# A change to a kernel

A Trainium2 kernel in Tile for eight cores. Each change is traced through the code before it is run; then its result is given, and at the end why.

## The inputs

From the reference program:

~~~python
D_MODEL = 1024
BATCH = 1
SEQ = 1024
DEPTH = 1
HEAD_DIM = 64
N_HEADS_A = 8
N_HEADS_B = 8
N_KV_B = 2
GQA_GROUP = N_HEADS_B // N_KV_B
D_A = N_HEADS_A * HEAD_DIM
D_B = N_HEADS_B * HEAD_DIM
D_KV_B = N_KV_B * HEAD_DIM
D_MIX = D_A + D_B
SPLITS = (D_A, 2 * D_A, 3 * D_A, 4 * D_A, 4 * D_A + D_B, 4 * D_A + D_B + D_KV_B, 4 * D_A + D_B + 2 * D_KV_B)
D_IN = 4 * D_A + 2 * D_B + 2 * D_KV_B
DIL_PATTERNS = ((128, 1), (512, 4), (2048, 16))
BLOCK = 128
GRID_W = 64
ROPE_THETA = 10000.0
N_BUCKETS = 32
MAX_DISTANCE = 1024
PLE_DIM = 256
EPS = 1e-6
NEG_INF = -1e30
kernel_name = "hybrid_dilated_gqa2drope_encoder_layer"
_drawn_inputs = setup_float32
def setup_float32(seed: int = 0) -> dict:
    key = jax.random.key(0)
    ks = jax.random.split(key, 13)
    f32 = jnp.float32
    x = jax.random.normal(ks[0], (BATCH, SEQ, D_MODEL), f32)
    p = jax.random.normal(ks[1], (DEPTH, BATCH, SEQ, PLE_DIM), f32)
    ln_g = 1.0 + 0.02 * jax.random.normal(ks[2], (DEPTH, D_MODEL), f32)
    w_in = jax.random.normal(ks[3], (DEPTH, D_MODEL, D_IN), f32) * D_MODEL ** -0.5
    qn_a = 1.0 + 0.02 * jax.random.normal(ks[4], (DEPTH, HEAD_DIM), f32)
    kn_a = 1.0 + 0.02 * jax.random.normal(ks[5], (DEPTH, HEAD_DIM), f32)
    qn_b = 1.0 + 0.02 * jax.random.normal(ks[6], (DEPTH, HEAD_DIM), f32)
    kn_b = 1.0 + 0.02 * jax.random.normal(ks[7], (DEPTH, HEAD_DIM), f32)
    w_out = jax.random.normal(ks[8], (DEPTH, D_MIX, D_MODEL), f32) * D_MIX ** -0.5
    w_ple = jax.random.normal(ks[9], (DEPTH, PLE_DIM, D_MODEL), f32) * PLE_DIM ** -0.5
    w_pgate = jax.random.normal(ks[10], (DEPTH, D_MODEL, D_MODEL), f32) * D_MODEL ** -0.5
    rel_bias = 0.5 * jax.random.normal(ks[11], (N_BUCKETS, N_HEADS_A), f32)
    return {"x": x, "p": p, "ln_g": ln_g, "w_in": w_in, "qn_a": qn_a, "kn_a": kn_a,
            "qn_b": qn_b, "kn_b": kn_b, "w_out": w_out, "w_ple": w_ple,
            "w_pgate": w_pgate, "rel_bias": rel_bias}
def setup_float32(seed=0):
    import zlib
    import numpy as np
    out = dict(_drawn_inputs(seed))
    spreads = {}
    factors = {'ln_g': 8.0,
     'qn_a': 8.0,
     'kn_a': 8.0,
     'qn_b': 8.0,
     'kn_b': 8.0,
     'rel_bias': 2.916,
     'p': 3.567,
     'w_ple': 3.582,
     'w_pgate': 5.101}
    for name, (base, spread) in spreads.items():
        noise = np.random.default_rng([zlib.crc32(name.encode()), seed]).standard_normal(out[name].shape)
        drawn = base * np.exp(spread * noise) if base else spread * noise
        out[name] = __import__('jax').numpy.asarray(drawn.astype(out[name].dtype))
    for name, factor in factors.items():
        out[name] = (out[name] * factor).astype(out[name].dtype)
    return out
def setup_inputs():
    return {k: jnp.asarray(v).astype(jnp.bfloat16) for k, v in setup_float32(0).items()}
~~~

## The kernel

This version passes the check below.

~~~python
import math
import numpy as np
from concourse import mybir, bass
from concourse.kernels.custom_comms.mesh import tile_mesh_alltoall_device
from concourse.libnrt import PhysicalAddress, get_dma_mask_from_physical
from concourse.replica_groups import logical_to_physical_core_id
F = mybir.ActivationFunctionType
A = mybir.AluOpType
X = mybir.AxisListType
ET = mybir.EngineType
BF = mybir.dt.bfloat16
FH = mybir.dt.float16
F32 = mybir.dt.float32
CORES = ("core_a", "core_b", "hbm")
EPS = 1e-6
MASK = -60000.0
GROUPS = [list(range(8))]
def input_shard_spec():
    return {"rel_bias": (None, CORES)}
def _bucket(rel):
    n = np.abs(rel)
    nf = np.maximum(n, 8).astype(np.float32)
    large = 8 + (np.log(nf / np.float32(8)) / np.float32(math.log(1024 / 8)) * np.float32(8)).astype(np.int32)
    large = np.minimum(large, 15)
    return np.where(rel > 0, 16, 0) + np.where(n < 8, n, large)
def _bias_const():
    o = np.zeros((33, 2, 512), np.float32)
    i = np.arange(512) - 255
    for s in range(2):
        d = i
        if s % 2 == 0:
            c = (np.abs(d) <= 64).astype(int)
        else:
            c = (np.abs(d) <= 64).astype(int) + (d % 4 == 0)
            d = 4 * d
        o[_bucket(d), s, np.arange(512)] = 1.0
        o[32, s] = np.where(c > 0, np.log(np.maximum(c, 1)), MASK)
    return o.reshape(33, 1024).astype(np.float16)
def _rope_const():
    n = 16
    inv = (10000.0 ** (-np.arange(n, dtype=np.float32) / n)).astype(np.float32)
    t = np.arange(1024)
    ang = np.concatenate([(t // 64)[:, None] * inv, (t % 64)[:, None] * inv], -1).astype(np.float32)
    out = np.stack([np.cos(ang), np.sin(ang)], 1)
    return out.reshape(8, 128, 2, 32).transpose(1, 2, 0, 3).reshape(128, 512).astype(np.float16)
def kernel(tc, ins, outs):
    nc = tc.nc
    x = ins["x"][0]
    w = ins["w_in"][0]
    V, S, G, T = nc.vector, nc.scalar, nc.gpsimd, nc.tensor
    eye = np.eye(128, dtype=np.float32)
    ident_c = nc.inline_tensor(np.concatenate([eye, eye[::-1]], 1).astype(np.float16), name="ident_c")
    rope_c = nc.inline_tensor(_rope_const(), name="rope_c")
    bias_c = nc.inline_tensor(_bias_const(), name="bias_c")
    bvec_d = nc.dram_tensor("bvec_d", [2, 512], FH)
    m_d = nc.dram_tensor("m_d", [1024], F32)
    v_d = nc.dram_tensor("v_d", [1024, 65], FH)
    with tc.sbuf_pool(name="cst", bufs=1) as cst, tc.sbuf_pool(name="wk", bufs=2) as wk, tc.sbuf_pool(name="wk3", bufs=3) as wk3, \
            tc.psum_pool(name="pA", bufs=3) as pA, tc.psum_pool(name="pS", bufs=2) as pS, \
            tc.manual_schedule(engines={ET.PE, ET.Activation, ET.DVE, ET.SP}):
        def big():
            return pA.tile([128, 1024], F32, name="a")
        dum = cst.tile([1, 2], F32, name="dum")
        V.memset(dum[:], 1.0)
        S.activation(dum[:, 0:1], dum[:, 0:1], F.Sqrt)
        idj = cst.tile([128, 256], FH, name="idj")
        ident, anti = idj[:, 0:128], idj[:, 128:256]
        gl = cst.tile([8, 128], BF, name="gl")
        xT = cst.tile([128, 8, 1024], BF, name="xT")
        wraw = cst.tile([128, 8, 8, 64], BF, name="wraw")
        wv = w.rearrange("(k p) n -> p k n", p=128)
        def load_sets(eng, k, sets, me):
            for st in sets:
                first, hop, n, dst = ((me * 64, 512, 4, slice(0, 7, 2)), (me * 64 + 2048, 768, 2, slice(1, 8, 6)),
                                      (me // 4 * 64 + 2560, 128, 2, slice(3, 6, 2)))[st]
                src = wv[:, k, bass.ds(first, 64)]
                src = bass.AP(src.tensor, src.offset, [list(src.ap[0]), [hop, n], [1, 64]])
                eng.dma_start(out=wraw[:, k, dst, :], in_=src)
        def load_cols(eng, ks, js, me):
            offs = [me * 64, me * 64 + 2048, me * 64 + 512, me // 4 * 64 + 2560,
                    me * 64 + 1024, me // 4 * 64 + 2688, me * 64 + 1536, me * 64 + 2816]
            for j in js:
                eng.dma_start(out=wraw[:, ks, j, :], in_=wv[:, ks, bass.ds(offs[j], 64)])
        def load_x(eng, k):
            eng.dma_start_transpose(out=xT[:, k, :], in_=x[:, k * 128:(k + 1) * 128])
        load_x(nc.sync, 0)
        S.dma_start(out=idj[:], in_=ident_c[:])
        S.dma_start(out=gl[:], in_=ins["ln_g"][0].rearrange("(k p) -> k p", p=128))
        rbb = cst.tile([32, 1], BF, name="rbb")
        S.dma_start(out=rbb[:], in_=ins["rel_bias"][:, :])
        bias_s = cst.tile([33, 1024], FH, name="bias_s")
        S.dma_start(out=bias_s[:], in_=bias_c[:])
        gbc = cst.tile([128, 2, 64], BF, name="gbc")
        S.dma_start(out=gbc[:, 0, :], in_=ins["qn_b"][0:1, :].broadcast_to([128, 64]))
        S.dma_start(out=gbc[:, 1, :], in_=ins["kn_b"][0:1, :].broadcast_to([128, 64]))
        mg_ = nc.gpsimd.partition_id()
        pid = nc.sync.partition_id()
        for k in range(6):
            load_sets(G, k, (1, 2), mg_)
        load_cols(G, slice(6, 8), range(1, 8, 2), mg_)
        for k in range(4):
            load_sets(nc.sync, k, (0,), pid)
            if k in (1, 2):
                load_x(nc.sync, k)
        load_x(nc.sync, 3)
        load_sets(nc.sync, 4, (0,), pid)
        load_x(nc.sync, 4)
        load_sets(nc.sync, 5, (0,), pid)
        load_x(nc.sync, 5)
        load_cols(nc.sync, slice(6, 8), range(0, 8, 2), pid)
        for k in range(6, 8):
            load_x(nc.sync, k)
        rope = cst.tile([128, 2, 8, 32], FH, name="rope")
        nc.sync.dma_start(out=rope[:].rearrange("p a b c -> p (a b c)"), in_=rope_c[:])
        ga2 = cst.tile([64, 2], BF, name="ga2")
        nc.sync.dma_start(out=ga2[:, 0:1], in_=ins["qn_a"][0:1, :].rearrange("a d -> d a"))
        nc.sync.dma_start(out=ga2[:, 1:2], in_=ins["kn_a"][0:1, :].rearrange("a d -> d a"))
        wz = cst.tile([128, 512], BF, name="wz")
        V.memset(wz[:], 0.0)
        ones = cst.tile([128, 1], BF, name="ones")
        V.memset(ones[:], 1.0)
        rb = cst.tile([33, 1], FH, name="rb")
        V.memset(rb[:], 1.0)
        warm0 = big()
        def heat(n, warm=None):
            warm = warm if warm is not None else warm0
            for _ in range(n):
                T.matmul(warm[:, 0:512], wz[:, 0:128], wz[:], start=True, stop=True)
        V.tensor_copy(rb[0:32, :], rbb[:])
        identb = cst.tile([128, 128], BF, name="identb")
        V.tensor_copy(identb[:], ident)
        lg = cst.tile([128, 8], F32, name="lg")
        heat(7)
        lgp = pS.tile([128, 8], BF, name="s")
        T.transpose(lgp[:], gl[:], identb[0:8, 0:8])
        V.tensor_copy(lg[:], lgp[:])
        heat(2)
        brow = cst.tile([1, 1024], FH, name="brow")
        bps = []
        for j in range(2):
            bps.append(pS.tile([1, 512], F32, name="s"))
            T.matmul(bps[j][:], rb[:], bias_s[:, j * 512:(j + 1) * 512], start=True, stop=True)
        qA = cst.tile([128, 1024], FH, name="qA")
        kA = cst.tile([128, 1024], FH, name="kA")
        qB = cst.tile([128, 1024], FH, name="qB")
        kB = cst.tile([128, 1024], FH, name="kB")
        vg = cst.tile([128, 8, 2, 130], FH, name="vg")
        for t in (qA, kA):
            G.memset(t[64:128, :], 0.0)
        for t in (qB, kB):
            G.memset(t[0:64, :], 0.0)
        G.memset(vg[:, :, :, 64:65], 2.0)
        gsc = cst.tile([128, 2, 64], F32, name="gsc")
        G.tensor_scalar(gsc[:, 0, :], gbc[:, 0, :], 0.125, None, A.mult)
        G.tensor_copy(gsc[:, 1, :], gbc[:, 1, :])
        gsw = cst.tile([128, 2, 64], F32, name="gsw")
        gv = gsc[:].rearrange("p a (b c) -> p (a b) c", c=2)
        gw = gsw[:].rearrange("p a (b c) -> p (a b) c", c=2)
        G.tensor_scalar(gw[:, :, 0:1], gv[:, :, 1:2], -1.0, None, A.mult)
        G.tensor_copy(gw[:, :, 1:2], gv[:, :, 0:1])
        RC = cst.tile([128, 8, 2, 64], FH, name="RC")
        RS = cst.tile([128, 8, 2, 64], FH, name="RS")
        for dst, tb, gg in ((RC, 0, gsc), (RS, 1, gsw)):
            for j in range(2):
                d = dst[:, :, j, :].rearrange("p t (d c) -> p t d c", c=2)
                g1 = gg[:, j:j + 1, :].rearrange("p o (d c) -> p o d c", c=2)
                G.tensor_tensor(d, rope[:, tb].unsqueeze(3).broadcast_to([128, 8, 32, 2]), g1.broadcast_to([128, 8, 32, 2]), A.mult)
        wt = cst.tile([128, 8, 512], FH, name="wt")
        epx = cst.tile([128, 4, 2], F32, name="epx")
        rx = cst.tile([128, 8], F32, name="rx")
        rt = cst.tile([128, 4, 8], F32, name="rt")
        ssq = cst.tile([128, 8, 4], F32, name="ssq")
        qk = cst.tile([128, 8, 4, 64], FH, name="qk")
        gA = cst.tile([64, 1], F32, name="gA")
        pj = [None] * 8
        bigs = []
        def pj_pair(t):
            b = big()
            bigs.append(b[:])
            pj[2 * t], pj[2 * t + 1] = b[:, 0:512], b[:, 512:1024]
        def proj(i, k):
            T.matmul(pj[i], xT[:, k, i * 128:(i + 1) * 128], wt[:, k, :], start=(k == 0), stop=(k == 7))
        for t in range(3):
            pj_pair(t)
        sacc = cst.tile([128, 1024], BF, name="sacc")
        sqx = []
        def wscale(*ks):
            for k in ks:
                V.tensor_scalar(wt[:, k, :], wraw[:, k].rearrange("p a b -> p (a b)"), lg[:, k:k + 1], None, A.mult)
        def xsquare(k):
            sqx.append(wk3.tile([128, 1024], BF, name="sqx"))
            S.activation(sqx[k][:], xT[:, k, :], F.Square)
        def xsum(k):
            V.tensor_tensor(sacc[:], sqx[0][:] if k == 1 else sacc[:], sqx[k][:], A.add)
        def step(k):
            xsquare(k)
            for i in range(6):
                proj(i, k)
        wscale(0)
        for j in range(2):
            V.tensor_copy(brow[:, j * 512:(j + 1) * 512], bps[j][:])
        wscale(1)
        p6 = pS.tile([128, 512], F32, name="s")
        pj[6] = p6[:]
        step(0)
        step(1)
        proj(6, 0)
        proj(6, 1)
        wscale(2, 3)
        xsum(1)
        step(2)
        xsum(2)
        step(3)
        wscale(4)
        xsum(3)
        step(4)
        wscale(5)
        xsum(4)
        proj(6, 2)
        step(5)
        wscale(6, 7)
        xsum(5)
        proj(6, 3)
        for k in (6, 7):
            step(k)
            xsum(k)
        def s1(t):
            sq = wk.tile([128, 2, 256], F32, name="sq")
            S.activation(sq[:], bigs[t].rearrange("p (u c) -> p u c", u=2)[:, :, 0:256], F.Square)
            return sq
        def s2(t, sq):
            V.tensor_reduce(ssq[:, 2 * t:2 * t + 2, :], sq[:].rearrange("p u (h d) -> p u h d", d=64), X.X, A.add)
        def s12(i):
            sq = wk.tile([128, 2, 256], F32, name="sq")
            S.activation(sq[:, 0, :], pj[i][:, 0:256], F.Square)
            return lambda: V.tensor_reduce(ssq[:, i, :], sq[:, 0, :].rearrange("p (h d) -> p h d", d=64), X.X, A.add)
        rtf = rt[:].rearrange("p t c -> p (t c)")
        epf = epx[:].rearrange("p t u -> p (t u)")
        def rt_eps(a, b):
            V.scalar_tensor_tensor(rtf[:, 4 * a:4 * b].rearrange("p (i h) -> p i h", h=4), ssq[:, a:b, :], 1.0 / 64,
                                   epf[:, a:b].unsqueeze(2).broadcast_to([128, b - a, 4]), A.mult, A.add)
        def rt_sqrt(a, b):
            S.activation(rtf[:, 4 * a:4 * b], rtf[:, 4 * a:4 * b], F.Sqrt)
        def rt_recip(a, b):
            V.reciprocal(rtf[:, 4 * a:4 * b], rtf[:, 4 * a:4 * b])
        def s3(t):
            sl = slice(2 * t, 2 * t + 2)
            fac = rt[:, t, :].rearrange("p (u h) -> p u h", u=2).unsqueeze(3).broadcast_to([128, 2, 4, 64])
            V.tensor_tensor(qk[:, sl], bigs[t].rearrange("p (u c) -> p u c", u=2)[:, :, 0:256].rearrange("p u (h d) -> p u h d", d=64), fac, A.mult)
            rope_b(t)
        def s3h(i):
            V.tensor_tensor(qk[:, i], pj[i][:, 0:256].rearrange("p (h d) -> p h d", d=64),
                            rtf[:, 4 * i:4 * i + 4].unsqueeze(2).broadcast_to([128, 4, 64]), A.mult)
        def rope_b(t):
            sl = slice(2 * t, 2 * t + 2)
            qb = qk[:, sl].rearrange("p u (j b) d -> p (u j) b d", b=2)[:, :, 1, :]
            qbc = qb.rearrange("p a (d c) -> p a d c", c=2)
            t1 = wk.tile([128, 4, 64], FH, name="t1")
            t2 = wk.tile([128, 4, 64], FH, name="t2")
            rc = RC[:, sl].rearrange("p u j d -> p (u j) d")
            rs = RS[:, sl].rearrange("p u j (d c) -> p (u j) d c", c=2)
            G.tensor_tensor(t1[:], qb, rc, A.mult)
            for c in range(2):
                G.tensor_tensor(t2[:].rearrange("p a (d c) -> p a d c", c=2)[:, :, :, c], qbc[:, :, :, 1 - c], rs[:, :, :, c], A.mult)
            G.tensor_tensor(qb, t1[:], t2[:], A.add)
        def vcopy(t, us=(0, 1)):
            for i in [2 * t + u for u in us]:
                S.activation(vg[:, i].rearrange("p b (j d) -> p j b d", d=65)[:, :, :, 0:64],
                             pj[i][:, 256:512].rearrange("p (j b d) -> p j b d", j=2, d=64), F.Copy, scale=rx[:, i:i + 1])
        def s4a_pe(t0, hot=0):
            tq = big()
            tk = tq if t0 == 0 else big()
            heat(hot, tq)
            vq = tq[:, 0:512].bitcast(FH)[0:64, 0:512]
            vk = tk[:, 512:1024].bitcast(FH)[0:64, 0:512]
            for u in range(4):
                for j, v in ((1, vk), (0, vq)):
                    T.transpose(v[:, u * 128:(u + 1) * 128], qk[:, 2 * t0 + u, 2 * j, :], ident)
            return slice(t0 * 256, (t0 + 2) * 256), vq, vk
        def s4a_k(cs, vq, vk):
            S.copy(kA[0:64, cs], vk)
        def s4a_q(cs, vq, vk):
            V.tensor_scalar(qA[0:64, cs], vq, gA[:], None, A.mult)
        def s4b(t, qeng, keng):
            tp = pS.tile([128, 2, 256], FH, name="s")
            for j in range(2):
                for u in range(2):
                    T.transpose(tp[:, j, u * 128:(u + 1) * 128], qk[:, 2 * t + u, 2 * j:2 * j + 2].rearrange("p b d -> p (b d)"), ident)
            cs = slice(t * 256, (t + 1) * 256)
            if qeng is S:
                S.copy(qB[64:128, cs], tp[64:128, 0, :])
            else:
                V.tensor_copy(qB[64:128, cs], tp[64:128, 0, :])
            if keng is S:
                S.copy(kB[64:128, cs], tp[64:128, 1, :])
            else:
                V.tensor_copy(kB[64:128, cs], tp[64:128, 1, :])
        def tail(i, ks=range(8)):
            for k in ks:
                proj(i, k)
        mp = pS.tile([128, 8], F32, name="s")
        for i in range(8):
            T.matmul(mp[:, i:i + 1], sacc[:, i * 128:(i + 1) * 128], ones[:], start=True, stop=True, skip_group_check=True)
        tail(6, range(4, 8))
        sq0 = s1(0)
        s2(0, sq0)
        V.tensor_scalar(rx[:], mp[:], 1.0 / 1024, EPS, A.mult, A.add)
        V.tensor_scalar(epf, rx[:], EPS, None, A.mult)
        p7 = pS.tile([128, 512], F32, name="s")
        pj[7] = p7[:]
        tail(7)
        sq1 = s1(1)
        s2(1, sq1)
        sq2 = s1(2)
        S.activation(rx[:], rx[:], F.Sqrt)
        rt_eps(0, 4)
        rt_sqrt(0, 4)
        s2(2, sq2)
        rt_eps(4, 6)
        rt_sqrt(4, 6)
        V.reciprocal(rx[:], rx[:])
        rt_recip(0, 4)
        s3(0)
        r6 = s12(6)
        vcopy(0)
        r6()
        rt_eps(6, 7)
        s3(1)
        rt_sqrt(6, 7)
        r7 = s12(7)
        vcopy(1)
        a0 = s4a_pe(0, 2)
        rt_recip(4, 7)
        s3(2)
        r7()
        rt_eps(7, 8)
        s3h(6)
        vcopy(2, (0,))
        rt_sqrt(7, 8)
        vcopy(2, (1,))
        rt_recip(7, 8)
        s3h(7)
        rope_b(3)
        s4a_k(*a0)
        V.scalar_tensor_tensor(gA[:], ga2[:, 0:1], 0.125, ga2[:, 1:2], A.mult, A.mult)
        s4a_q(*a0)
        a2 = s4a_pe(2, 4)
        s4a_k(*a2)
        s4a_q(*a2)
        for i in (6, 7):
            V.tensor_scalar(vg[:, i].rearrange("p b (j d) -> p j b d", d=65)[:, :, :, 0:64],
                            pj[i][:, 256:512].rearrange("p (j b d) -> p j b d", j=2, d=64), rx[:, i:i + 1], None, A.mult)
        S.activation(dum[:, 0:1], dum[:, 0:1], F.Exp)
        sg = cst.tile([128, 8, 2, 64], FH, name="sg")
        gview = vg[:, :, :, 65:129].rearrange("p a b c -> p (a b) c")
        sgv = sg[:].rearrange("p a b c -> p (a b) c")
        S.activation(sgv, gview, F.Tanh, scale=0.5)
        nc.sync.dma_start(out=bvec_d[:].rearrange("a b -> (a b)").unsqueeze(0), in_=brow[:])
        strips = cst.tile([128, 2, 384], FH, name="strips")
        bsrc = bvec_d[0:1, 0:384]
        nc.sync.dma_start(out=strips[:], in_=bass.AP(bsrc.tensor, bsrc.offset, [[1, 128], [512, 2], [1, 384]]))
        wo = cst.tile([128, 8, 1024], BF, name="wo")
        nc.sync.dma_start(out=wo[0:64], in_=ins["w_out"][0, 0:512].rearrange("(k p) n -> p k n", p=64))
        nc.sync.dma_start(out=wo[64:128], in_=ins["w_out"][0, 512:1024].rearrange("(k p) n -> p k n", p=64))
        wp = cst.tile([128, 2, 1024], BF, name="wp")
        nc.sync.dma_start(out=wp[:], in_=ins["w_ple"][0].rearrange("(k p) n -> p k n", p=128))
        pr = cst.tile([128, 256], BF, name="pr")
        for h in range(2):
            nc.sync.dma_start(out=pr[h * 64:(h + 1) * 64, :], in_=ins["p"][0, 0, bass.ds(pid * 64 + h * 512, 64), :])
        wg = cst.tile([128, 8, 1024], BF, name="wg")
        wgv = ins["w_pgate"][0].rearrange("(k p) n -> p k n", p=128)
        def load_wg(a, b):
            nc.sync.dma_start(out=wg[:, a:b, :], in_=wgv[:, a:b, :])
        load_wg(0, 1)
        nc.sync.dma_start(out=v_d[:].rearrange("(i p) c -> p i c", p=128), in_=vg[:, :, 0, 0:65])
        load_wg(1, 4)
        nA = cst.tile([128, 2, 8], F32, name="nA")
        n2 = cst.tile([128, 8], F32, name="n2")
        cc2 = cst.tile([128, 2, 8], F32, name="cc2")
        mB = cst.tile([128, 8], F32, name="mB")
        y = cst.tile([128, 8, 2, 64], BF, name="y")
        yT = cst.tile([128, 8, 128], BF, name="yT")
        rden = cst.tile([128, 2, 8], F32, name="rden")
        PA = cst.tile([128, 2, 8, 256], FH, name="PA")
        PT = cst.tile([128, 8, 8, 128], FH, name="PT")
        accs = cst.tile([65, 1024], BF, name="accs")
        PX = cst.tile([128, 4, 1024], FH, name="PX")
        def window(i):
            return min(max(128 * i - 64, 0), 768)
        def units(pat, g):
            out = []
            for n in range(4):
                i = 4 * g + n
                if pat == 0:
                    s = window(i)
                    out.append((slice(128 * i, 128 * i + 128), slice(s, s + 256), s - 128 * i + 128))
                else:
                    r, h = i // 2, i % 2
                    out.append((slice(r + 512 * h, r + 512 * h + 509, 4), slice(r, r + 1021, 4), 128 - 128 * h))
            return out
        def a_p1(pat, g):
            sp = big()
            us = units(pat, g)
            for b in range(2):
                x0, x1 = us[2 * b][2], us[2 * b + 1][2]
                st = strips[:, pat, x0:x0 + 256]
                st = bass.AP(st.tensor, st.offset, [list(st.ap[0]), [x1 - x0, 2], [1, 256]])
                T.matmul(sp[:, b * 512:(b + 1) * 512], anti, st, start=True, stop=False, skip_group_check=True)
                for n in (2 * b, 2 * b + 1):
                    T.matmul(sp[:, n * 256:(n + 1) * 256], qA[:, us[n][0]], kA[:, us[n][1]], start=False,
                             stop=(n % 2 == 1), skip_group_check=True)
            V.tensor_reduce(nA[:, pat, 4 * g:4 * g + 4], sp[:].rearrange("p (a b) -> p a b", a=4), X.X, A.max, negate=True)
            return sp
        def pta(pat, i, kb):
            return wt[:, 4 * pat + 2 * (i // 4) + (i % 4) // 2, ((i % 2) * 2 + kb) * 128:((i % 2) * 2 + kb + 1) * 128]
        def a_exp(pat, g, sp):
            for n in range(4):
                i = 4 * g + n
                S.activation(PA[:, pat, i, :], sp[:, n * 256:(n + 1) * 256], F.Exp, bias=nA[:, pat, i:i + 1])
            k = 4 * pat + 2 * g
            nc.sync.dma_start_transpose(out=wt[:, k:k + 2, :].rearrange("p a (b c) -> p (a b) c", c=128),
                                        in_=PA[:, pat, 4 * g:4 * g + 4, :].rearrange("p a b -> p (a b)"))
        def b_p1(i):
            sp = big()
            for h in range(2):
                T.matmul(sp[:, h * 512:(h + 1) * 512], qB[:, i * 128:(i + 1) * 128], kB[:, h * 512:(h + 1) * 512], start=True, stop=True)
            V.tensor_reduce(mB[:, i:i + 1], sp[:], X.X, A.max, negate=True)
            return sp
        def b_exp(i, sp):
            n = 2 * (i % 4)
            P = wraw[:, n:n + 2].bitcast(FH).rearrange("p a b c -> p (a b c)") if i < 4 else PX[:, i - 4, :]
            S.activation(P, sp[:], F.Exp, bias=mB[:, i:i + 1])
            if i < 6:
                nc.sync.dma_start_transpose(out=PT[:, i], in_=P)
            if i == 5:
                load_wg(4, 6)
            return P
        def b_tr(i, P, engs):
            tp = big()
            v = tp[:, 512:1024].bitcast(FH)
            for j in range(8):
                T.transpose(v[:, j * 128:(j + 1) * 128], P[:, j * 128:(j + 1) * 128], ident)
            w_ = 1024 // len(engs)
            for n, e in enumerate(engs):
                d = PT[:, i].rearrange("p a b -> p (a b)")[:, n * w_:(n + 1) * w_]
                if e is S:
                    S.copy(d, v[:, n * w_:(n + 1) * w_])
                else:
                    V.tensor_copy(d, v[:, n * w_:(n + 1) * w_])
        def b_pv(h, ns=range(4), po=None):
            po = po if po is not None else big()[:, 0:260].rearrange("p (n c) -> p n c", c=65)
            for n in ns:
                for j in range(8):
                    T.matmul(po[:, n, :], PT[:, 4 * h + n, j, :], vg[:, j, 1, 0:65], start=(j == 0), stop=(j == 7))
            return po
        def b_rec(h, po):
            V.reciprocal(rden[:, 1, 4 * h:4 * h + 4], po[:, :, 64:65].rearrange("p a b -> p (a b)"))
        def b_mul(h, po, n):
            i = 4 * h + n
            V.scalar_tensor_tensor(y[:, i, 1, :], po[:, n, 0:64], rden[:, 1, i:i + 1], sg[:, i, 1, :], A.mult, A.mult)
        acc = [None, None]
        def a_dil(h):
            acc[h] = pS.tile([65, 512], F32, name="s")
            for r in range(4):
                for g in range(2):
                    T.matmul(acc[h][:, r:r + 509:4], vcl[:, g, r, :], pta(1, 2 * r + h, g), start=(r == 0 and g == 0), stop=True, skip_group_check=True)
        dn = cst.tile([128, 8], F32, name="dn")
        t1 = cst.tile([128, 8, 64], FH, name="ta1")
        t2 = cst.tile([128, 8, 64], FH, name="ta2")
        near, dil = [None, None], [None, None]
        def a_mm(h):
            po = pS.tile([128, 512], F32, name="s")
            near[h] = po[:, 0:260].rearrange("p (n c) -> p n c", c=65)
            dil[h] = po[:, 264:396].bitcast(BF).rearrange("p (n c) -> p n c", c=66)
            for n in range(4):
                i = 4 * h + n
                for kb in range(2):
                    v = vg[:, i // 7 * 6 + kb, 0, 0:65] if i in (0, 7) else vsh[:, i - 1 + kb, :]
                    T.matmul(near[h][:, n, :], pta(0, i, kb), v, start=(n == 0 and kb == 0), stop=(kb == 1), skip_group_check=True)
            for n in range(4):
                i = 4 * h + n
                T.transpose(dil[h][:, n, 0:65], accs[:, i * 128:(i + 1) * 128], identb[0:65, 0:65])
        def a_fin(h):
            sl = slice(4 * h, 4 * h + 4)
            V.tensor_tensor(t2[:, sl, :], dil[h][:, :, 0:64], cc2[:, 1, sl].unsqueeze(2).broadcast_to([128, 4, 64]), A.mult)
            V.tensor_tensor(t1[:, sl, :], near[h][:, :, 0:64], cc2[:, 0, sl].unsqueeze(2).broadcast_to([128, 4, 64]), A.mult)
            V.tensor_tensor(t1[:, sl, :], t1[:, sl, :], t2[:, sl, :], A.add)
            V.tensor_tensor(y[:, sl, 0, :], t1[:, sl, :], sg[:, sl, 0, :], A.mult)
        def y_t(h):
            yp = big()[:, 0:256].bitcast(BF).rearrange("p (n c) -> p n c", n=4)
            for n in range(4):
                T.transpose(yp[:, n, :], y[:, 4 * h + n].rearrange("p a b -> p (a b)"), identb[:])
            if h:
                S.copy(yT[:, 4:8, :], yp)
            else:
                V.tensor_copy(yT[:, 0:4, :], yp)
        yr = [cst.tile([128, 8, 64], BF, name=f"yr{h}") for h in range(2)]
        og = [cst.tile([64, 8, 1024 - 512 * (h > 0)], BF, name=f"og{h}") for h in range(3)]
        E, B = {}, {}
        E[0, 0] = a_p1(0, 0)
        E[0, 1] = a_p1(0, 1)
        s4b(0, V, V)
        s4b(1, V, V)
        a_exp(0, 0, E[0, 0])
        vsh = cst.tile([128, 7, 65], FH, name="vsh")
        nc.sync.dma_start(out=vsh[:], in_=v_d[64:960, :].rearrange("(i p) c -> p i c", p=128))
        vcl = cst.tile([128, 2, 4, 65], FH, name="vcl")
        nc.sync.dma_start(out=vcl[:].rearrange("p g r c -> p g (r c)"), in_=v_d[:].rearrange("(g p r) c -> p g (r c)", g=2, r=4))
        E[1, 0] = a_p1(1, 0)
        a_exp(0, 1, E[0, 1])
        s4b(2, S, S)
        E[1, 1] = a_p1(1, 1)
        s4b(3, S, S)
        xm = cst.tile([128, 2, 8, 64], BF, name="xm")
        for h in range(2):
            G.tensor_copy(xm[:, h], xT[:, :, bass.ds(mg_ * 64 + h * 512, 64)])
        pT = cst.tile([128, 2, 128], BF, name="pT")
        pp = pS.tile([128, 128], F32, name="s")[:].bitcast(BF).rearrange("p (k c) -> p k c", k=2)
        for k in range(2):
            T.transpose(pp[:, k, :], pr[:, k * 128:(k + 1) * 128], identb[:])
        warmB = pS.tile([128, 512], F32, name="s")
        B[0] = b_p1(0)
        V.tensor_copy(pT[:], pp)
        heat(2, warmB)
        nc.sync.dma_start(out=m_d[:].rearrange("(h p r) -> p r h", h=2, r=4), in_=nA[:, 1, :].rearrange("p (r h) -> p r h", h=2))
        a_exp(1, 0, E[1, 0])
        B[1] = b_p1(1)
        heat(1, warmB)
        a_exp(1, 1, E[1, 1])
        G.dma_start(out=n2[:], in_=m_d[:].rearrange("(i p) -> p i", p=128))
        B[2] = b_p1(2)
        heat(1, warmB)
        G.tensor_scalar(sgv, sgv, 1.0, None, A.add)
        G.tensor_tensor(sgv, sgv, gview, A.mult)
        b_exp(0, B[0])
        B[3] = b_p1(3)
        heat(1, warmB)
        b_exp(1, B[1])
        B[4] = b_p1(4)
        heat(2, warmB)
        b_exp(2, B[2])
        B[5] = b_p1(5)
        b_exp(3, B[3])
        heat(1, warmB)
        a_dil(0)
        B[6] = b_p1(6)
        b_exp(4, B[4])
        heat(1, warmB)
        a_dil(1)
        nm = cst.tile([128, 8], F32, name="nm")
        V.tensor_tensor(nm[:], nA[:, 0, :], n2[:], A.min)
        V.tensor_tensor(cc2[:, 0, :], nm[:], nA[:, 0, :], A.subtract)
        V.tensor_tensor(cc2[:, 1, :], nm[:], n2[:], A.subtract)
        B[7] = b_p1(7)
        b_exp(5, B[5])
        po0 = b_pv(0, range(3))
        for h in range(2):
            G.tensor_copy(yr[h][:, 0, 0:4], PT[:, 5, 0, 0:4])
        P6 = b_exp(6, B[6])
        S.copy(accs[:, 0:512], acc[0][:])
        S.activation(cc2[:], cc2[:], F.Exp)
        P7 = b_exp(7, B[7])
        S.copy(accs[:, 512:1024], acc[1][:])
        a_mm(0)
        b_pv(0, (3,), po0)
        b_tr(6, P6, [S])
        sl = slice(0, 4)
        V.tensor_tensor(dn[:, sl], dil[0][:, :, 64], cc2[:, 1, sl], A.mult)
        V.tensor_tensor(rden[:, 0, sl], near[0][:, :, 64], cc2[:, 0, sl], A.mult)
        b_rec(0, po0)
        V.tensor_tensor(dn[:, sl], dn[:, sl], rden[:, 0, sl], A.add)
        b_mul(0, po0, 0)
        V.reciprocal(dn[:, sl], dn[:, sl])
        b_mul(0, po0, 1)
        V.tensor_tensor(cc2[:, :, sl], cc2[:, :, sl], dn[:, sl].unsqueeze(1).broadcast_to([128, 2, 4]), A.mult)
        b_mul(0, po0, 2)
        b_tr(7, P7, [S])
        V.tensor_tensor(t2[:, sl, :], dil[0][:, :, 0:64], cc2[:, 1, sl].unsqueeze(2).broadcast_to([128, 4, 64]), A.mult)
        V.tensor_tensor(t1[:, sl, :], near[0][:, :, 0:64], cc2[:, 0, sl].unsqueeze(2).broadcast_to([128, 4, 64]), A.mult)
        b_mul(0, po0, 3)
        V.tensor_tensor(t1[:, sl, :], t1[:, sl, :], t2[:, sl, :], A.add)
        a_mm(1)
        sl1 = slice(4, 8)
        V.tensor_tensor(dn[:, sl1], dil[1][:, :, 64], cc2[:, 1, sl1], A.mult)
        V.tensor_tensor(y[:, sl, 0, :], t1[:, sl, :], sg[:, sl, 0, :], A.mult)
        V.tensor_tensor(rden[:, 0, sl1], near[1][:, :, 64], cc2[:, 0, sl1], A.mult)
        po1 = b_pv(1, range(2))
        y_t(0)
        b_pv(1, (2, 3), po1)
        S.copy(wg[:, 6:8, 0:1], yT[:, 0:2, 0:1])
        load_wg(6, 8)
        V.tensor_tensor(dn[:, sl1], dn[:, sl1], rden[:, 0, sl1], A.add)
        b_rec(1, po1)
        V.reciprocal(dn[:, sl1], dn[:, sl1])
        yb = cst.tile([128, 4, 64], FH, name="yb")
        for n in range(4):
            S.activation(yb[:, n, :], po1[:, n, 0:64], F.Copy, scale=rden[:, 1, 4 + n:5 + n])
        V.tensor_tensor(cc2[:, :, sl1], cc2[:, :, sl1], dn[:, sl1].unsqueeze(1).broadcast_to([128, 2, 4]), A.mult)
        a_fin(1)
        V.tensor_tensor(y[:, sl1, 1, :], yb[:], sg[:, sl1, 1, :], A.mult)
        ple = cst.tile([128, 8, 128], F32, name="ple")
        pl = big()
        for m in range(8):
            for k in range(2):
                T.matmul(pl[:, m * 128:(m + 1) * 128], wp[:, k, m * 128:(m + 1) * 128], pT[:, k, :], start=(k == 0), stop=(k == 1))
        S.mul(ple[:].rearrange("p a b -> p (a b)"), pl[:], 0.5)
        heat(2, big())
        def a2a(h):
            tile_mesh_alltoall_device(tc, yr[h][:], yT[:, 4 * h:4 * h + 4, :].rearrange("p a b -> p (a b)").rearrange("p (s f) -> p s f", s=8),
                                      replica_groups=GROUPS)
        x1b = [cst.tile([128, 8, 64], BF, name=f"x1b{h}") for h in range(2)]
        def x1(h, mh):
            ms = slice(4 * mh, 4 * mh + 4)
            xo = pS.tile([128, 4, 64], F32, name="s")
            for m in range(4 * mh, 4 * mh + 4):
                for r in range(8):
                    T.matmul(xo[:, m % 4, :], wo[:, r, m * 128:(m + 1) * 128], yr[h][:, r, :], start=(r == 0), stop=(r == 7))
            V.tensor_tensor(x1b[h][:, ms, :], xo[:], xm[:, h, ms, :], A.add)
        th = {}
        def gate(h):
            gp = [pS.tile([128, 4, 64], F32, name="s") for _ in range(2)]
            for kk in (0, 4):
                for m in range(8):
                    for k in range(kk, kk + 4):
                        T.matmul(gp[m // 4][:, m % 4, :], wg[:, k, m * 128:(m + 1) * 128], x1b[h][:, k, :], start=(m % 4 == 0 and k == 0), stop=(k == 7),
                                 skip_group_check=True)
                    if kk and m % 4 == 3:
                        th[h, m // 4] = wk.tile([128, 4, 64], F32, name="th")
                        S.activation(th[h, m // 4][:], gp[m // 4][:], F.Tanh, scale=0.5)
        def out_t(h, c, op, fill):
            ms = slice(4 * c, 4 * c + 4)
            o = wk.tile([128, 4, 64], BF, name="o")
            V.scalar_tensor_tensor(o[:], th[h, c][:], 1.0, ple[:, ms, h * 64:(h + 1) * 64], A.add, A.mult)
            if not fill:
                V.tensor_tensor(o[:], o[:], x1b[h][:, ms, :], A.add)
            return o
        def out_mm(op, o, fill):
            for m in range(4):
                T.matmul(op[:, m * 128:(m + 1) * 128], o[:, m, :], identb[:], start=(not fill and m == 0), stop=True, skip_group_check=True)
        def send(cc, sem, i):
            h, cols = ((0, slice(0, 1024)), (1, slice(0, 512)), (1, slice(512, 1024)))[i]
            for arm in tc.SwitchCoreId([ET.Pool, ET.SP], n=256):
                rank = arm.logical % 8
                phys = [logical_to_physical_core_id(arm.logical - rank + r, node_id_4=arm.node_id_4) for r in range(8)]
                masks = [get_dma_mask_from_physical(c, phys[0]) for c in phys]
                if rank:
                    to = PhysicalAddress.from_phys(phys[0], node_id=arm.node_id_4)
                    cc.remote_dma(og[i][:, rank, :], ob[i][:], remote_sem=sem, pid=to.pnc, routing_id=to.rid, dma_engine_mask=masks[rank])
                else:
                    cc.wait_entry_barrier(synchronizes=[og[i][:]])
                    ov = outs[0][0, h * 512:(h + 1) * 512, cols].rearrange("(r p) f -> p r f", p=64)
                    nc.sync.dma_start(out=ov[:, 0, :], in_=ob[i][:])
                    cc.wait_inc(sem, sum(m.bit_count() for m in masks[1:]), acquire=[og[i][:, 1:8, :]])
                    nc.sync.dma_start(out=ov[:, 1:8, :], in_=og[i][:, 1:8, :])
        a2a(0)
        x1(0, 0)
        y_t(1)
        a2a(1)
        for h in range(3):
            G.tensor_copy(og[h][:, 0, 0:4], yT[0:64, 4, 0:4])
        x1(0, 1)
        ob = [cst.tile([64, 1024 - 512 * (i > 0)], BF, name=f"ob{i}") for i in range(3)]
        with tc.collective(replica_groups=GROUPS, shared_outs=[o[:] for o in og], sems=3) as cc:
            gate(0)
            oo = [out_t(0, c, None, False) for c in range(2)]
            x1(1, 0)
            for c in range(2):
                op = pA.tile([64, 512], F32, name="a")
                out_mm(op, oo[c], False)
                S.copy(ob[0][:, 512 * c:512 * c + 512], op[:])
            send(cc, cc.sems[0], 0)
            x1(1, 1)
            gate(1)
            ops = []
            for c in range(2):
                ops.append(pA.tile([64, 512], F32, name="a"))
                for m in range(4):
                    T.matmul(ops[c][:, m * 128:(m + 1) * 128], x1b[1][:, 4 * c + m, :], identb[:], start=(m == 0), stop=False, skip_group_check=True)
            for c in range(2):
                out_mm(ops[c], out_t(1, c, None, True), True)
                S.copy(ob[1 + c][:], ops[c][:])
                send(cc, cc.sems[1 + c], 1 + c)
~~~

## The check

Each version is built for the chip and then run in the instruction-level simulator with its race detector on. The run must end, and the outputs must be finite and agree with the reference within bounds. A version can fail by a data race, a semaphore race, a deadlock, NaN or inf, wrong values, a read of memory that it has not written, or a refusal by the build. The simulator fills memory that was never written with NaN and refuses most reads of bytes that still belong to an earlier tile. Tile gives a tile its slot at its first write; tiles of one tag take their slots in the order in which the code first writes them, while other ready work may be reordered; a deadlock over slots is found when the kernel is built.

## Change 1, to the kernel above

~~~diff
--- before.py
+++ after.py
@@ -553,40 +553,38 @@
         V.tensor_tensor(cc2[:, 1, :], nm[:], n2[:], A.subtract)
         B[7] = b_p1(7)
         b_exp(5, B[5])
+        a_mm(0)
         po0 = b_pv(0, range(3))
         for h in range(2):
             G.tensor_copy(yr[h][:, 0, 0:4], PT[:, 5, 0, 0:4])
+        S.copy(accs[:, 0:512], acc[0][:])
         P6 = b_exp(6, B[6])
-        S.copy(accs[:, 0:512], acc[0][:])
         S.activation(cc2[:], cc2[:], F.Exp)
         P7 = b_exp(7, B[7])
         S.copy(accs[:, 512:1024], acc[1][:])
-        a_mm(0)
         b_pv(0, (3,), po0)
         b_tr(6, P6, [S])
-        sl = slice(0, 4)
+        b_tr(7, P7, [S])
+        a_mm(1)
+        sl, sl1 = slice(0, 4), slice(4, 8)
         V.tensor_tensor(dn[:, sl], dil[0][:, :, 64], cc2[:, 1, sl], A.mult)
         V.tensor_tensor(rden[:, 0, sl], near[0][:, :, 64], cc2[:, 0, sl], A.mult)
+        V.tensor_tensor(dn[:, sl], dn[:, sl], rden[:, 0, sl], A.add)
+        V.reciprocal(dn[:, sl], dn[:, sl])
         b_rec(0, po0)
-        V.tensor_tensor(dn[:, sl], dn[:, sl], rden[:, 0, sl], A.add)
+        V.tensor_tensor(cc2[:, :, sl], cc2[:, :, sl], dn[:, sl].unsqueeze(1).broadcast_to([128, 2, 4]), A.mult)
         b_mul(0, po0, 0)
-        V.reciprocal(dn[:, sl], dn[:, sl])
-        b_mul(0, po0, 1)
-        V.tensor_tensor(cc2[:, :, sl], cc2[:, :, sl], dn[:, sl].unsqueeze(1).broadcast_to([128, 2, 4]), A.mult)
-        b_mul(0, po0, 2)
-        b_tr(7, P7, [S])
         V.tensor_tensor(t2[:, sl, :], dil[0][:, :, 0:64], cc2[:, 1, sl].unsqueeze(2).broadcast_to([128, 4, 64]), A.mult)
         V.tensor_tensor(t1[:, sl, :], near[0][:, :, 0:64], cc2[:, 0, sl].unsqueeze(2).broadcast_to([128, 4, 64]), A.mult)
+        b_mul(0, po0, 1)
+        V.tensor_tensor(t1[:, sl, :], t1[:, sl, :], t2[:, sl, :], A.add)
+        b_mul(0, po0, 2)
+        V.tensor_tensor(y[:, sl, 0, :], t1[:, sl, :], sg[:, sl, 0, :], A.mult)
         b_mul(0, po0, 3)
-        V.tensor_tensor(t1[:, sl, :], t1[:, sl, :], t2[:, sl, :], A.add)
-        a_mm(1)
-        sl1 = slice(4, 8)
         V.tensor_tensor(dn[:, sl1], dil[1][:, :, 64], cc2[:, 1, sl1], A.mult)
-        V.tensor_tensor(y[:, sl, 0, :], t1[:, sl, :], sg[:, sl, 0, :], A.mult)
         V.tensor_tensor(rden[:, 0, sl1], near[1][:, :, 64], cc2[:, 0, sl1], A.mult)
-        po1 = b_pv(1, range(2))
         y_t(0)
-        b_pv(1, (2, 3), po1)
+        po1 = b_pv(1)
         S.copy(wg[:, 6:8, 0:1], yT[:, 0:2, 0:1])
         load_wg(6, 8)
         V.tensor_tensor(dn[:, sl1], dn[:, sl1], rden[:, 0, sl1], A.add)
~~~

### Trace

1. The hunk, in order.
- `a_mm(0)` moves from after `S.copy(accs[:, 512:1024], acc[1][:])` to before `po0 = b_pv(0, range(3))`. It touches a `pS` tile (tag "s", two slots), `wt`, `vg`, `vsh`, `accs[:, 0:512]` and `identb`.
- `S.copy(accs[:, 0:512], acc[0][:])` moves ahead of `b_exp(6, ...)`, but stays after the new `a_mm(0)`.
- `b_tr(7, ...)` and `a_mm(1)` move up, before the Vector work of half 0. They touch one `pA` slot, one `pS` slot and `PT[:, 7]`.
- `sl` and `sl1` are set together.
- The `dn`, `rden`, `cc2`, `t1`, `t2` and `y` operations of half 0 are reordered.
- `b_pv(1)` is issued whole after `y_t(0)`, instead of split around it.

2. What does `a_mm(0)` read? For n = 0..3 it multiplies `pta(0, i, kb)` by `vg` or `vsh`, both written earlier. It then runs `T.transpose(dil[h][:, n, 0:65], accs[:, i * 128:(i + 1) * 128], identb[0:65, 0:65])`. With h = 0 the columns are 0:128, 128:256, 256:384 and 384:512, so all of `accs[:, 0:512]` is read.

3. Who writes `accs[:, 0:512]` before that? `accs = cst.tile([65, 1024], BF, name="accs")` only names the tile. Its only writers are the two `S.copy` lines. In the changed order the first of them stands after `a_mm(0)`. Previously both copies preceded it. The four transposes therefore have no producer in program order, and `accs` has no slot yet, since a slot is given at the first write. The suspicion stands: the dependency between copy and transposes has turned from read-after-write into write-after-read.

4. Which slot does `po` of `a_mm(0)` need? The last tiles of tag "s" in first-write order are `pp`, `warmB`, `acc[0]`, `acc[1]`. `pp` is done after `V.tensor_copy(pT[:], pp)`, so `acc[0]` takes its slot. `warmB` is last written by the `heat(1, warmB)` before `a_dil(1)`, so `acc[1]` takes that one. Both slots are then full. `po` of `a_mm(0)` is the third tile and needs `acc[0]` or `acc[1]` to end.

5. When do they end? The only reader of `acc[0]` is `S.copy(accs[:, 0:512], acc[0][:])`, and of `acc[1]` the later copy into columns 512:1024. Can the first copy run before `a_mm(0)`? It writes the bytes that the four earlier transposes read, so it must wait for those transposes. They write `dil[0]`, part of the same `po`, and follow its near matmuls on TensorE. Those matmuls wait for the slot of `po`.

6. Does the second copy open a way out? It writes columns 512:1024, which `a_mm(0)` does not read. It stands behind the first copy on ScalarE, however, and the kernel lists `ET.Activation` and `ET.PE` in `tc.manual_schedule`. The Trainium skill's PSUM page states that ScalarE's queue is strict FIFO. The second copy cannot pass the first, so `acc[1]` is not freed either. The cycle is: `po` first write → release of `acc[0]` → first copy → transposes → `po` first write.

7. The remaining places. `b_tr(7)` early: `pA` holds `po0`, the tile of `b_tr(6)` and that of `b_tr(7)`, three tiles in three slots, with `B[6]` and `B[7]` ended by their exps. This closes. `a_mm(1)` early would follow both copies and take the slot of `acc[1]`, leaving half 0 live in the other: two of two. That closes too.

8. The Vector reorder: `dn` is summed from `dil` and `rden`, inverted, multiplied into `cc2`, and only then are `t2` and `t1` formed from `cc2`. `b_rec(0, po0)` precedes each `b_mul`. `sl1` is defined before its first use. `y_t(0)` follows the `y[:, sl, 0, :]` write and all four `b_mul`. `po1` needs a `pA` slot after `yp`; the tiles of `b_tr(6)` and `b_tr(7)` have ended by then. No new fault here.

9. Ranking. Two faults share one cause, the transposes placed before the copy. The slot cycle needs no execution: it is met while slots are assigned, and it holds on every schedule that keeps the listed order. The read of unwritten `accs` would show when the simulator runs, or earlier if the builder objects to a read without a writer; the printed lines do not show such a check. The slot deadlock is forecast first, with the unwritten read as the runner-up.

Verdict before the run: it deadlocks (chance of passing: 2 in 100).

### Result

The version deadlocked.

~~~text
concourse.bass_interp.DeadlockException: Deadlock detected!
Tile s_646 (needed by I-647, InstMatmult from kernel.py::479) is waiting for a slot of tag 's' (without tag= or offset=, a tile's tag is its name) of pool 'pS' (bufs=2); all of that tag's slots are held by s_610, s_626.
If the tiles on a line above must be live at the same time, raise bufs= for their tag or give some of them another tag.
Core 0, ins I-648, InstMatmult from kernel.py::479 deadlocked waiting for instruction I-647, InstMatmult from kernel.py::479 to start in instruction I-648
Core 0, ins I-649, InstMatmult from kernel.py::479 deadlocked waiting for instruction I-648, InstMatmult from kernel.py::479 to start in instruction I-649
Core 0, ins I-653, InstMatmult from kernel.py::479 deadlocked waiting for instruction I-648, InstMatmult from kernels/tile_own_7
~~~

## Trying a fix

Steps 4 to 6 found this: s_646 is `po` of `a_mm(0)`, its first write I-647, and the holders s_610 and s_626 are `acc[0]` and `acc[1]`. The message is cut. The first `accs` copy must precede `a_mm(0)`, which can then stay early.

~~~diff
--- before.py
+++ after.py
@@ -554,9 +554,9 @@
         B[7] = b_p1(7)
         b_exp(5, B[5])
+        S.copy(accs[:, 0:512], acc[0][:])
         a_mm(0)
         po0 = b_pv(0, range(3))
         for h in range(2):
             G.tensor_copy(yr[h][:, 0, 0:4], PT[:, 5, 0, 0:4])
-        S.copy(accs[:, 0:512], acc[0][:])
         P6 = b_exp(6, B[6])
         S.activation(cc2[:], cc2[:], F.Exp)
~~~

The copy needs only `a_dil(0)` and the ScalarE work up to `b_exp(5)`. It frees one `pS` slot for `po` and gives the transposes written columns. `a_mm(1)` follows the second copy and takes the slot of `acc[1]`. In `pA`, `po0` and the two `b_tr` tiles fill three slots as `B[5]`, `B[6]` and `B[7]` end. The early `b_tr(7)` and the single `b_pv(1)` carry the remaining risk, which looks small. Chance of passing: 93 in 100.

The patched version passed the check.

The pass confirms that the first copy before `a_mm(0)` breaks the cycle, and that the early `b_tr(7)`, `a_mm(1)` and single `b_pv(1)` run correctly beside it, though none was tested alone and the patched version was not run on a chip. The patch cures the fault and keeps the change. The order it adds is needed: `a_mm(0)`, and `b_pv(0, range(3))` behind it on TensorE, wait for that copy. The printed code shows no other place to mend.

## Why change 1 failed

The deciding rule is stated with the check and in the message: a tile gets its slot at its first write, and tag "s" of `pS` has two. An `acc` tile gives its slot up only after its `S.copy` into `accs`. Before the change both copies stood ahead of `a_mm(0)`, so a slot was free for `po` and the transposes had a writer.

On a chip. The build stops while the instructions are being ordered, so no program exists and nothing reaches a chip.

The trace in hindsight. The forecast and its cause were right; steps 4 to 6 decided it, and they hold.

Step 6 leans on `tc.manual_schedule` keeping the listed ScalarE order, whose rules are not printed, and step 5 on the write-after-read dependency; the truncated message shows neither. The runner-up in step 9, the read of unwritten `accs`, was never reached, since the build stopped first. The patched version lacks it, because the first copy stands before `a_mm(0)`. It keeps the early `a_mm(0)`, `b_tr(7)` and `a_mm(1)` and the Vector reorder, so its pass agrees with steps 7 and 8.

To carry over. When a block that first writes a tile of a full tag is moved earlier, check that the reads which release an older tile can run without waiting for the block. Neither they nor, where `tc.manual_schedule` keeps the listed order of their engine, the work ahead of them on it may depend on the block, and a releasing instruction that overwrites bytes which the block reads earlier in program order does depend on it.
